# A change to a kernel

A Trainium2 kernel in raw Bass. Each change is traced through the code before it is run; then its result is given, and at the end why.

## The inputs

From the reference program:

~~~python
D_MODEL = 1024
BATCH = 1
SEQ = 256
DEPTH = 2
D_FF = 2816
RET_HEADS = 4
RET_QK_DIM = 128
RET_V_DIM = 128
RET_CHUNK = 128
MLA_HEADS = 8
MLA_NOPE = 64
MLA_ROPE = 32
MLA_V = 64
Q_LORA = 256
KV_LORA = 128
Q_BLOCK = 128
ROPE_THETA = 10000.0
EPS = 1e-6
RET_Q_W = RET_HEADS * RET_QK_DIM
RET_V_W = RET_HEADS * RET_V_DIM
IN_SPLITS = [RET_Q_W, RET_Q_W, RET_V_W, RET_V_W, Q_LORA, KV_LORA, MLA_ROPE]
IN_WIDTH = sum(IN_SPLITS)
IN_OFFSETS = list(np.cumsum(IN_SPLITS)[:-1])
MIX_WIDTH = RET_HEADS * RET_V_DIM + MLA_HEADS * MLA_V
DEPTH_2 = 1
GRID_W = 64
ATTN_HEADS = 8
ATTN_KV_HEADS = 2
GQA_GROUP = ATTN_HEADS // ATTN_KV_HEADS
HEAD_DIM = 64
ROPE_AXIS_DIM = HEAD_DIM // 2
HGRN_HEADS = 4
HGRN_DK = 128
HGRN_DV = 128
HGRN_CHUNK = 32
HGRN_SCALE = HGRN_DK ** -0.5
N_GROUPS = 4
EXPERTS_PER_GROUP = 8
N_EXPERTS = N_GROUPS * EXPERTS_PER_GROUP
TOP_K = 2
D_EXPERT = 512
ATTN_Q_W = ATTN_HEADS * HEAD_DIM
ATTN_KV_W = ATTN_KV_HEADS * HEAD_DIM
HGRN_K_W = HGRN_HEADS * HGRN_DK
def setup_inputs(seed=0):
    out = dict(first_inputs(seed))
    for name, value in second_inputs(seed + 1).items():
        if name != "x":
            out[name + "_2"] = value
    return out
def setup_inputs(seed=0):
    import zlib
    import numpy as np
    out = dict(_drawn_inputs(seed))
    spreads = {}
    factors = {'ret_head_norm': 3.318,
     'q_lat_norm': 7.483,
     'kv_lat_norm': 6.282,
     'qn_nope': 5.081,
     'qn_rope': 8.0,
     'kn_nope': 8.0,
     'kn_rope': 8.0,
     'g_mix_2': 3.902,
     'q_norm_2': 8.0,
     'k_norm_2': 8.0,
     'hgrn_norm_2': 18.97,
     'lb_fwd_2': 3.49,
     'lb_bwd_2': 3.903,
     'b_router_group_2': 30.456,
     'b_router_expert_2': 64.0,
     'g_ffn_2': 8.0,
     'w_router_group_2': 3.465,
     'w_router_expert_2': 3.402,
     'w_exp_gate_2': 3.228,
     'w_exp_up_2': 3.019,
     'w_exp_down_2': 3.013}
    for name, (base, spread) in spreads.items():
        noise = np.random.default_rng([zlib.crc32(name.encode()), seed]).standard_normal(out[name].shape)
        drawn = base * np.exp(spread * noise) if base else spread * noise
        out[name] = __import__('jax').numpy.asarray(drawn.astype(out[name].dtype))
    for name, factor in factors.items():
        out[name] = (out[name] * factor).astype(out[name].dtype)
    return out
~~~

## The kernel

This version passes the check below. Parts that the changes do not touch are left out, as marked.

~~~python
import math
from contextlib import ExitStack
import numpy as np
import concourse.bass as bass
from concourse import mybir
ACT = mybir.ActivationFunctionType
ALU = mybir.AluOpType
F32 = mybir.dt.float32
F32R = mybir.dt.float32r
I32 = mybir.dt.int32
AX = mybir.AxisListType.X
P = 128
D = 1024
S = 256
T = S // P
KC = D // P
# ... lines 17 to 21 left out
HALF = 1024
# ... lines 23 to 27 left out
QD = NOPE + ROPE
# ... lines 29 to 32 left out
GH, GD, GC = 4, 128, 32
NCH = S // GC
CPT = P // GC
BATCH_MIX2 = 10
MID_ROOTS = 6
NG, EG, NE, FE = 4, 8, 32, 512
BS = 32
Q = P // BS
MAXB = 2 * S // BS + NE
FK = FE // P
# ... lines 43 to 48 stand in the diff
    m, c = np.arange(P)[:, None, None], np.arange(S)[None, None, :]
    rel = (c - m).astype(np.float64)
    decay = np.where(rel >= 0, np.exp(np.maximum(rel, 0) * lg[None, :, None]), 0.0) * RD ** -0.5
    keep = np.where(np.arange(P)[:, None] >= np.arange(P)[None, :], 0.0, -1e30)
    mask = np.concatenate([keep, np.zeros((P, P)), keep], axis=1)
    inv = [1.0 / (np.float32(10000.0) ** (np.arange(0, d, 2, dtype=np.float32) / np.float32(d))) for d in (RD, ROPE)]
    freq = np.broadcast_to(np.concatenate(inv).astype(np.float32), (P, NF))
    ids = [np.repeat(np.arange(S // 64), 64), np.tile(np.arange(64), S // 64)]
    fr = np.float32(10000.0) ** (-np.arange(0, AD // 2, 2, dtype=np.float32) / np.float32(AD // 2))
    angle = np.concatenate([i.astype(np.float32)[:, None] * fr for i in ids], axis=1)
    axial = np.stack([np.cos(angle), np.sin(angle)]).reshape(2, T, P, AD // 2).transpose(2, 0, 1, 3)
    same = np.arange(P)[:, None] // GC == np.arange(P)[None, :] // GC
    later = np.arange(P)[None, :] >= np.arange(P)[:, None]
    reach = np.stack([same & later, same & later.T], axis=1).astype(np.int32)
    carry = np.broadcast_to((np.arange(HALF) % GC != 0).astype(np.float32), (P, HALF))
    p, k = np.arange(P)[:, None], np.arange(MAXB + 1)[None, :]
    slots = p % BS + BS * k
    ids = np.arange(NE)[None, :]
    parts = [ids - 64, BS * k, slots, BS * np.arange(1, S // BS)[None, :], ids]
    route = np.concatenate([np.broadcast_to(w, (P, w.shape[1])) for w in parts], axis=1).astype(np.float32)
    before = np.triu(np.ones((P, P)), 1)
    square = np.concatenate([before, np.ones((P, P))], axis=1).astype(np.float32)
    return {"route": np.ascontiguousarray(route), "square": square, "axial": np.ascontiguousarray(axial.astype(np.float32)), "reach": reach, "carry": np.ascontiguousarray(carry),
            "ident": np.eye(P, dtype=np.float32), "decay": decay.astype(np.float32),
            "causal": mask.astype(np.float32), "freq": np.ascontiguousarray(freq)}
TWO_PI = (6.28125, 1.9350051879882812e-3, 3.019916050561733e-7)
PI_BELOW = 3.1415925
def program(nc, a, out, stages):
    with ExitStack() as ctx:
# ... lines 78 to 83 left out
        def at(name, shape, kb, dt=F32):
            return nc.alloc_sbuf_tensor_at(name, shape, dt, offset=base + int(kb * KB))
        raw = at("raw", [P, 2, 3, 2 * HALF], 0)
        whi = at("whi", [P, SLOTS, HALF], 48, F32R)
        wlo = at("wlo", [P, SLOTS, HALF], 72, F32R)
        x = at("x", [P, T, D], 96)
        xn = at("xn", [P, T, D], 104)
        hboth = at("hboth", [P, KC, 2, S], 112, F32R)
        hhi, hlo = hboth[:, :, 0, :], hboth[:, :, 1, :]
        gain = at("gain", [P, D], 108)
# ... lines 94 to 96 left out
        gcols = at("gcols", [P, len(NORMS), KC], 207)
# ... lines 98 to 122 left out
        qkT = [at(f"qkT{o}", [P, RH, S], kb) for o, kb in enumerate((170, 104))]
# ... lines 124 to 138 left out
        state = [[at(f"state{d}{s_}", [P, GH * GD], kb + 16 * d if s_ < 6 else 172 + 2 * d)
                  for s_, kb in enumerate((128, 130, 136, 138, 140, 142, 0))] for d in range(2)]
# ... lines 141 to 143 left out
        carry = at("carry", [P, HALF], 172)
# ... lines 145 to 163 left out
        a_pT = [at(f"a_pT{j}", [P, AKV, 2 * S], kb) for j, kb in enumerate((176, 180, 184, 168))]
        gate = [at(f"gate{c}", [P, T, 512], kb) for c, kb in enumerate((160, 164, 132, 140))]
# ... lines 166 to 174 left out
        sin_m = at("sin_m", [P, T, ROPE // 2], 199.125)
        g_ret = at("g_ret", [P, RH * RD], 199.25)
        g_lat = at("g_lat", [P, LAT], 201.25)
        g_q = at("g_q", [P, ROPE], 202.75)
        g_k = at("g_k", [P, ROPE], 203.125)
        small = at("small", [P, 6, 64], 203.5)
        gate_b = at("gate_b", [P, 2, S], 150)
# ... lines 182 to 189 stand in the diff
        logits = at("logits", [P, T, LOGITS], 120)
        pick = at("pick", [P, T, 2, NE], 120.5)
        both = at("both", [P, T, NE], 122)
        place = at("place", [P, T, 2, NE], 122.25)
        e8 = at("e8", [P, T, NE], 122.75)
        g4 = at("g4", [P, T, 6, NG], 123)
        x8 = at("x8", [P, T, 6, EG], 123.25)
        blocks = at("blocks", [P, 3, NE], 123.75)
        fcum = at("fcum", [P, NE + 1], 125)
        cum = at("cum", [P, NE + 1], 124.25, I32)
        one = at("one", [P, T, 12], 124.5)
        diag = at("diag", [P, 8, P], 194.75)
        y_sb = at("y_sb", [P, D // Q], 206)
        h_e = at("h_e", [P, KC, BS], 121)
        e_th = at("e_th", [P, FE // Q], 202.25)
        e_sg = at("e_sg", [P, FE // Q], 202.75)
        e_hid = at("e_hid", [P, FE // Q], 126)
        e_hidT = at("e_hidT", [P, FK, BS], 126.5)
        take = at("take", [P, T, BS], 125.75)
        logitsT = at("logitsT", [P, S], 127)
        logits_odd = at("logits_odd", [P, S], 202.25)
        hits = at("hits", [P, 2 * T, BS], 125.25)
        w_router = at("w_router", [P, KC, LOGITS], 200)
        b_router = at("b_router", [P, LOGITS], 201.25)
        route = at("route", [P, 2 * NE + 2 * (MAXB + 1) + S // BS - 1], 192.5)
# ... lines 215 to 218 left out
        rel = at("rel", [P, 2 * T, MAXB + 1], 201.4375)
# ... lines 220 to 233 left out
        consts_loaded = sem("consts_loaded")
# ... lines 235 to 354 left out
        gu_landed = [sem(f"gu_landed{e}") for e in range(RING)]
        gu_rest_landed = [sem(f"gu_rest_landed{e}") for e in range(RING)]
        gu_half_done = sem("gu_half_done")
        down_landed = [sem(f"down_landed{e}") for e in range(RING)]
# ... lines 359 to 368 left out
        ydown_done = sem("ydown_done")
# ... lines 370 to 393 left out
        def turned(i):
            return KC * i
# ... lines 396 to 415 left out
        def mid_jobs(l):
            w, uq, ukv, wo = a["w_in"], a["w_uq"], a["w_ukv"], a["w_o"]
            jobs = []
            def rows_of(c0, n):
                for k in range(2):
                    jobs.append((w[l, k * 512:(k + 1) * 512, c0:c0 + n].rearrange("(k p) n -> p k n", p=P), 2 * n))
# ... lines 422 to 429 left out
            for k in (2, 3, 0, 1):
                jobs.append((wo[l, k * S:(k + 1) * S, :].rearrange("(k p) (c n) -> p c k n", p=P, n=512), HALF))
            return jobs
        def mix2_jobs():
            w, wa, wh, wo = (a[n + "_2"] for n in ("w_in", "w_attn_branch", "w_hgrn_branch", "w_out"))
            jobs = []
            for c0, n in [(1280, 512), (1792, 512), (768, 512), (2304, 512), (0, 512), (2816, 512), (512, 256),
                          (3328, 512), (3840, 512), (4352, 512), (4864, 512)]:
                for k in range(2):
                    jobs.append((w[0, k * 512:(k + 1) * 512, c0:c0 + n].rearrange("(k p) n -> p k n", p=P), 2 * n))
            for ww in (wh, wa):
                for c in range(2):
                    jobs.append((ww[0, :, c * 512:(c + 1) * 512].rearrange("(k p) n -> p k n", p=P), HALF))
            for k in range(2):
                for c in range(2):
                    jobs.append((wo[0, k * 512:(k + 1) * 512, c * 512:(c + 1) * 512].rearrange("(k p) n -> p k n", p=P), HALF))
# ... lines 446 to 453 left out
        def landed_view(par, st, job, half):
            r = raw[:, par, job % 3, :]
            if st[0] == "ffn":
                if job < 2:
                    return r.rearrange("p (k f) -> p k f", f=2 * P)[:, :, half * P:(half + 1) * P]
                return r[:, half * HALF:(half + 1) * HALF]
# ... lines 460 to 472 left out
        def _(sp):
# ... lines 474 to 477 left out
            def load_constants():
                sp.dma_start(decay[:], a["decay"]).then_inc(consts_loaded, 16)
                sp.dma_start(causal[:], a["causal"]).then_inc(consts_loaded, 16)
            def ffn_batch(i, par, cols, wait):
                _, l, n = plan[i][0]
                wg, wu, wd = (a[f"ffn{n}_w_{w}"] for w in ("gate", "up", "down"))
                for j in range(3):
                    if wait is not None:
                        sp.wait_ge(lo_ready, wait[j])
                    if j < 2:
                        src = (wg, wu)[j][l, :, bass.ds(cols * 2 * P, 2 * P)].rearrange("(k p) f -> p k f", p=P)
                        dst = raw[:, par, j, :].rearrange("p (k f) -> p k f", f=2 * P)
                    else:
                        src = wd[l, bass.ds(cols * 2 * P, 2 * P), :].rearrange("(h p) n -> p h n", p=P)
                        dst = raw[:, par, j, :].rearrange("p (h n) -> p h n", n=D)
                    sp.dma_start(dst, src).then_inc(raw_landed[par][j], 16)
            def mid_batch(i, k, wait):
                par = (plan[i][1] + k) % 2
                for j in range(3):
                    if wait is not None:
                        sp.wait_ge(lo_ready, wait[j])
                    src, n = (mid_jobs(plan[i][0][1]) if plan[i][0][0] == "mid" else mix2_jobs())[3 * k + j]
                    dst = raw[:, par, j, 0:2 * n]
                    if len(src.shape) == 3:
                        dst = dst.rearrange("p (k n) -> p k n", n=src.shape[2])
                    if len(src.shape) == 4:
                        dst = dst.rearrange("p (c k n) -> p c k n", c=src.shape[1], n=src.shape[3])
                    sp.dma_start(dst, src).then_inc(raw_landed[par][j], 16)
            for i, (st, b, m) in enumerate(plan):
                before = [None if i == 0 else last_use(i - 1, batches(i - 1) - 2 + k) for k in range(2)]
                if st[0] == "ffn":
# ... lines 509 to 512 left out
                        load_constants()
                    with sp.Fori(0, 4) as r:
                        for k in range(2):
                            ffn_batch(i, (b + 3 + k) % 2, r * 2 + (3 + k), [w + r * 12 for w in last_use(i, k + 1)])
                else:
                    for k in range(batches(i)):
                        mid_batch(i, k, before[k] if k < 2 else last_use(i, k - 2))
# ... lines 520 to 535 stand in the diff
                st, b, m = plan[last]
# ... lines 537 to 556 stand in the diff
                piece(jobs - 6)
                sp.wait_ge(mh_ready, 2)
                sp.wait_ge(ptr_ready, 8 * kinds("mid") + 6)
                kept_part(0, kept_landed)
                piece(jobs - 5)
                sp.wait_ge(ptr_ready, 8 * kinds("mid") + 8)
# ... lines 563 to 569 stand in the diff
                gate_up_part(2, 2, 4, 5, consts_loaded)
                sp.wait_ge(yt_ready, 6)
                gate_up_part(2, 2, 1, 2, consts_loaded)
                piece(jobs - 3)
                sp.wait_ge(merged_ready, 4)
                gate_up_part(2, 2, 5, 6, gu_rest_landed[2])
                sp.wait_ge(yt_ready, 8)
                gate_up_part(2, 2, 2, 4, gu_landed[2])
                sp.wait_ge(split_used, OPEN + mid_pos(last, jobs - 3, 0) + 1)
                gate_up_part(1, 1, 0, 2, consts_loaded)
                gate_up_part(1, 1, 6, 8, consts_loaded)
                piece(jobs - 2)
                piece(jobs - 1)
# ... lines 583 to 589 stand in the diff
                sp.wait_ge(xn_ready, T)
                sp.wait_ge(logits_done, 4)
                kept_part(2, kept_landed)
                sp.wait_ge(cum_ready, 1)
                for j in range(RING):
# ... lines 595 to 611 stand in the diff
                        sp.wait_ge(x_ready, 4 * len(stages) - 2 * (T - 1 - t))
                    elif h == 0:
                        sp.wait_ge(x_ready, 4 * len(plan) + t + 1)
                    else:
                        sp.wait_ge(xn_ready, 2 * T + t + 1)
                    sp.dma_start(out[0, t * P:(t + 1) * P, h * 512:(h + 1) * 512],
                                 (xn if moe else x)[:, t, h * 512:(h + 1) * 512]).then_inc(stored, 16)
            sp.wait_ge(stored, 32 * T)
        @block.gpsimd
        def _(gp):
# ... lines 622 to 624 left out
            def rsqrt(w, y=r, c0=0):
                means[0] += 1
                gp.wait_ge(mean_ready, means[0])
                nc.gpsimd.tensor_tensor(y[:, 0:w], small[:, 1, c0:c0 + w], minus_half[:, 0:w], ALU.pow).then_inc(root_ready, 1)
# ... lines 629 to 633 left out
            for i, (st, b, m) in enumerate(plan):
                if st[0] == "mix2":
                    gp.wait_ge(x_ready, 4 * (i - 1))
                    for dst, src in [(axial[:], a["axial"]), (lb_in[:], a["lb_cols"]), (carry[:], a["carry"]), (reach[:], a["reach"]),
# ... lines 638 to 640 left out
                        gp.dma_start(dst, src).then_inc(m2_loaded, 16)
# ... lines 642 to 646 left out
                    for e in range(2):
                        weights = g_64[:, e, :].rearrange("p (o d s) -> p o d s", o=1, s=2)
                        for c, (o, k) in enumerate([(0, 0), (1, 1), (1, 0), (0, 1)]):
# ... lines 650 to 655 left out
                if st[0] == "mid":
                    if last_mid is not None:
# ... lines 658 to 662 left out
                    for dst, src in [
# ... lines 664 to 666 left out
                    ]:
                        gp.dma_start(dst, src.broadcast_to([P, dst.shape[1]])).then_inc(mgain_loaded, 16)
                    for o, name in enumerate(("qn_nope", "kn_nope")):
# ... lines 670 to 673 left out
                    for o, turn in enumerate((cos_m, sin_m)):
# ... lines 675 to 698 left out
            if moe:
                gp.wait_ge(msc_ready, MH * kinds("mid") + 8)
                for dst, src in [
# ... lines 702 to 705 left out
                ]:
                    gp.dma_start(dst, src).then_inc(tables_loaded, 16)
                gp.wait_ge(yt_ready, 4)
                gp.dma_start(gain[:], a["g_ffn_2"][0:1, :].broadcast_to([P, D])).then_inc(tables_loaded, 16)
                rsqrt(T, nr[:, 0, :])
        @block.scalar
        def _(act):
            def split_hi(st, par, value, job, half, m, slot, inc=1):
                act.wait_ge(raw_landed[par][job % 3], value)
                if not (isinstance(m, int) and m < SLOTS):
# ... lines 716 to 718 left out
            def norm_columns(i):
                if i == 0:
                    act.wait_ge(rest_loaded, 32)
                for k in range(KC):
# ... lines 723 to 732 left out
            def first_splits(i):
                st, b, m = plan[i]
                for o, (job, half) in enumerate([(0, 0), (1, 0), (0, 1), (1, 1)]):
                    split_hi(st, b % 2, batch_value(b, 0), job, half, first4(m)[o], first4(m)[o], 2 if o == 1 else 1)
            def ffn(i):
# ... lines 738 to 742 left out
                def window(c, o, r, last=False):
# ... lines 744 to 752 left out
                    for j in range(2):
                        split_hi(plan[i + 1][0] if last else st, (b + k + 1) % 2, batch_value(b + k + 1, r),
# ... lines 755 to 759 left out
                with act.Fori(0, 5) as r:
                    for o in range(4):
                        window(r * 4 + o, o, r)
                for o in (20, 21):
                    window(o, o, 0, last=True)
            def splitter(i):
                st, b, m = plan[i]
                done = [0]
                def splits(upto):
                    for o in range(done[0], upto + 1):
# ... lines 770 to 775 left out
                    done[0] = upto + 1
                return splits
            def mixer(i):
# ... lines 779 to 783 left out
                def turned_heads(o, t):
                    if o:
                        act.wait_ge(gkq_ready, 2 * z + 2)
                    for hh in range(2):
                        act.wait_ge(mtr_ready, 8 * z + 4 * o + 2 * t + hh + 1)
                        dst = (qfT, kfT)[o][0:QD, 4 * hh:4 * hh + 4, t * P:(t + 1) * P]
                        src = bank[(4, 6)[t] + hh][0:QD, :].rearrange("p (h c) -> p h c", c=P)
                        if o:
                            ins = nc.scalar.activation(dst, src, ACT.Identity, scale=gkq[0:QD, 2:3])
                        else:
                            ins = nc.scalar.activation(dst, src, ACT.Copy)
# ... lines 795 to 894 left out
            def mixer2(i):
# ... lines 896 to 899 left out
                def per_head(out, in_, scale, bias, func, d, ready):
                    for h in range(GH):
                        ins = nc.scalar.activation(out[:, h, :], in_[:, h, :], func, bias=bias[:, d, h:h + 1],
                                                   scale=scale if isinstance(scale, float) else scale[:, d, h:h + 1])
# ... lines 904 to 913 left out
                def factors(d):
# ... lines 915 to 920 left out
                    last = GC - 1 if d == 0 else 0
                    nc.scalar.activation(dec[:, d, :, :], g_l[d][:].rearrange("p h (n c) -> p h n c", c=GC)[:, :, :, last],
# ... lines 923 to 946 left out
                def high(g, k0, k1, cols, src):
                    act.wait_ge(yt_ready, g + 1)
                    nc.scalar.activation(hhi[:, k0:k1, cols], src[:].rearrange("p (k c) -> p k c", k=k1 - k0), ACT.Copy).then_inc(yhi_ready, 1)
# ... lines 950 to 1044 left out
            def experts(i):
# ... lines 1046 to 1077 left out
                total = act.value_load(cum[0:1, NE:NE + 1], min_val=NE, max_val=MAXB)
                with act.Fori(0, total) as k:
                    act.wait_ge(gu_done, k + 1)
                    nc.scalar.activation(e_th[:], bank[4][:, 0:P], ACT.Tanh, scale=0.5).then_inc(eth_ready, 1)
                    act.wait_ge(ydown_done, k + 1)
                    nc.scalar.activation(y_sb[:], bank[5][:, 0:D // Q], ACT.Copy).then_inc(y_copied, 1)
# ... lines 1084 to 1093 left out
            for i, (st, b, m) in enumerate(plan):
# ... lines 1095 to 1107 left out
        def _(dve):
# ... lines 1109 to 1120 left out
            def first_splits(i, part):
                st, b, m = plan[i]
                for o, (job, half) in list(enumerate([(0, 0), (1, 0), (0, 1), (1, 1)]))[part]:
# ... lines 1124 to 1143 left out
            def mean_eps(c0, c1, n):
                return nc.vector.tensor_scalar(small[:, 1, c0:c1], small[:, 0, c0:c1], 1.0 / n, EPS, ALU.mult, ALU.add)
            def norm_columns(i):
                if i == 0:
                    dve.wait_ge(rest_loaded, 32)
                for k in range(KC):
# ... lines 1150 to 1153 left out
            def norm_mean(i):
                dve.wait_ge(squares_ready, 2 * i + 2)
                root([mean_eps(0, T, D)])
# ... lines 1157 to 1173 left out
            def update_row(i, scale, t):
                for h in range(2):
                    result(i, t, h)
                    by = nr[:, scale, t:t + 1] if isinstance(scale, int) else scale
# ... lines 1178 to 1183 left out
            def ffn(i):
# ... lines 1185 to 1188 left out
                def window(c, o, last=False):
# ... lines 1190 to 1208 left out
                    for j in range(2):
                        split_lo(plan[i + 1][0] if last else st, (b + k + 1) % 2, j, o % 2,
# ... lines 1211 to 1214 left out
                with dve.Fori(0, 5) as r:
                    for o in range(4):
                        window(r * 4 + o, o)
                for o in (20, 21):
                    window(o, o, last=True)
                update_x(i, 1)
            def splitter(i):
                st, b, m = plan[i]
                done = [0]
                def splits(upto):
                    for o in range(done[0], upto + 1):
# ... lines 1226 to 1231 left out
                    done[0] = upto + 1
                return splits
            def sum_squares(c0, src, n):
                return nc.vector.tensor_reduce(small[:, 0, c0:c0 + n], src, AX, ALU.add)
            def mixer(i):
# ... lines 1237 to 1254 left out
                def per_head(c0, n):
                    return r[:, c0:c0 + n].rearrange("p (g o) -> p g o", o=1)
# ... lines 1257 to 1298 left out
                for t in range(T):
                    for o, (c0, c1) in enumerate([(0, S), (S, LAT)]):
                        nc.vector.scalar_tensor_tensor(latn[:, t, c0:c1], b4[:, t, c0:c1],
                                                       r[:, 2 * o + t:2 * o + t + 1], g_lat[:, c0:c1],
# ... lines 1303 to 1409 left out
            def mixer2(i):
# ... lines 1411 to 1445 left out
                def state_exponents(d):
                    last = GC - 1 if d == 0 else 0
                    dve.wait_ge(t2_ready, 3 * d + 2)
                    nc.vector.tensor_tensor(chunks(g_z[d]), column(g_l[d], last), chunks(g_z[d]), ALU.subtract).then_inc(t2_ready, 1)
                def weigh(d):
# ... lines 1451 to 1455 left out
                    for n, (h0, h1) in enumerate(halves(d)):
# ... lines 1457 to 1503 left out
                def low(g, k0, k1, cols, src):
                    dve.wait_ge(yhi_ready, g + 1)
                    nc.vector.tensor_tensor(hlo[:, k0:k1, cols], src[:].rearrange("p (k c) -> p k c", k=k1 - k0),
                                            hhi[:, k0:k1, cols].bitcast(F32), ALU.subtract).then_inc(ylo_ready, 1)
# ... lines 1508 to 1645 left out
                nc.vector.tensor_tensor(w_router[:], w_router[:], gcols[:, i + 1, :].rearrange("p (k o) -> p k o", o=1).broadcast_to([P, KC, LOGITS]),
# ... lines 1647 to 1654 left out
            def experts(i):
                low = route[:, 0:NE]
                c = NE
                first_slot = route[:, c:c + MAXB + 1]
                c += MAXB + 1
                slot_of = route[:, c:c + MAXB + 1]
                c += MAXB + 1
                c += S // BS - 1
# ... lines 1663 to 1676 left out
                root([mean_eps(0, T, D)])
# ... lines 1678 to 1691 left out
                V.memset(cum[:, 0:1].bitcast(F32), 0.0)
# ... lines 1693 to 1726 left out
                V.tensor_tensor(hits[:, 0:T, :], iota.rearrange("p (o s) -> p o s", o=1).broadcast_to([P, T, BS]),
                                before_me[:, :, 0:1].broadcast_to([P, T, BS]), ALU.is_equal).then_inc(take_step, 1)
                dve.wait_ge(take_step, 1)
                V.tensor_tensor(take[:], hits[:, 0:T, :], both[:, :, 0:1].broadcast_to([P, T, BS]), ALU.mult).then_inc(take_ready, 1)
                dve.wait_ge(counts_done, 2)
                link(V.tensor_scalar(blocks[:, 0, :], bank[7][:, 0:NE], 1.0, (BS - 1) / 2, ALU.max, ALU.add))
                link(V.tensor_scalar(blocks[:, 1, :], blocks[:, 0, :], 1.0 / BS, ROUNDER, ALU.mult, ALU.add))
                link(V.tensor_tensor_scan(fcum[:, 1:NE + 1], blocks[:, 1, :], blocks[:, 2, :], 0.0, ALU.add, ALU.subtract))
                V.tensor_copy(cum[:, 1:NE + 1], fcum[:, 1:NE + 1]).then_inc(cum_ready, 1)
                def slots_to_columns(value_):
                    dve.wait_ge(gathered, value_)
                    V.transpose(h_e[:].rearrange("p k s -> p (k s)"), bank[6][:, 0:D // Q]).then_inc(he_ready, 1)
                slots_to_columns(1)
                first_block = fcum[:, 0:NE].rearrange("p (o n) -> p o n", o=1).broadcast_to([P, T, NE])
                link(V.scalar_tensor_tensor(e8[:], first_block, float(BS), bank[5][:, 0:T * NE].rearrange("p (t n) -> p t n", t=T),
# ... lines 1742 to 1744 left out
                link(V.tensor_tensor(rel[:].rearrange("p (t e) m -> p t e m", e=2),
                                     one[:, :, 2:4].rearrange("p t (e o) -> p t e o", o=1).broadcast_to([P, T, 2, MAXB + 1]),
                                     first_slot.rearrange("p (a o m) -> p a o m", a=1, o=1).broadcast_to([P, T, 2, MAXB + 1]), ALU.subtract))
                def tokens_to_slots(kk, value_):
                    V.tensor_tensor(hits[:], iota.rearrange("p (o s) -> p o s", o=1).broadcast_to([P, 2 * T, BS]),
                                    rel[:, :, kk].broadcast_to([P, 2 * T, BS]), ALU.is_equal).then_inc(take_step, 1)
# ... lines 1751 to 1753 left out
                for v, col in enumerate((2, 3)):
# ... lines 1755 to 1757 left out
                total = dve.value_load(cum[0:1, NE:NE + 1], min_val=NE, max_val=MAXB)
                with dve.Fori(0, total) as k:
                    tokens_to_slots(bass.ds(k + 1, 1), k + 2)
# ... lines 1761 to 1769 left out
                    V.scalar_tensor_tensor(give[:], rows4[:, 0, :], slot_of[:, bass.ds(k, 1)], rows4[:, 2, :], ALU.is_equal, ALU.mult)
                    V.scalar_tensor_tensor(give2[:], rows4[:, 1, :], slot_of[:, bass.ds(k, 1)], rows4[:, 3, :],
# ... lines 1772 to 1794 left out
            for i, (st, b, m) in enumerate(plan):
# ... lines 1796 to 1814 left out
        def _(pe):
            def three(o, sh, sl, mh, ml, first, last, shared=False):
                nc.tensor.matmul(o, sh, mh, start=first, stop=False, skip_group_check=shared)
                nc.tensor.matmul(o, sh, ml, start=False, stop=False, skip_group_check=shared)
                return nc.tensor.matmul(o, sl, mh, start=False, stop=last, skip_group_check=shared)
# ... lines 1820 to 1840 left out
            def ffn(i):
# ... lines 1842 to 1847 left out
                def low_products(out_, wl, mm, used):
                    pe.wait_ge(lo_ready, mm + 1)
                    for k in range(KC):
                        ins = nc.tensor.matmul(out_[:, 0:S], wl[:, k, :], hhi[:, k, :], start=False, stop=k == KC - 1,
                                               skip_group_check=True)
                    ins.then_inc(split_used, used)
                def gate_up(o, mg, mu, sg_, su_, scale=False):
                    for e, (mm, slot) in enumerate([(mg, sg_), (mu, su_)]):
                        wh, wl = parts(slot)
                        out_ = (G_, U_)[e][o % 2]
                        if scale and e == 0:
                            row_scale(i)
                        pe.wait_ge(lo_ready, mm + 1)
                        for k in range(KC):
                            high_product(out_, wh, k)
                        low_products(out_, wl, mm, 1)
                def first_gate_up(mg, mu):
                    gate, up = ((G_[0], *parts(mg), mg, 1), (U_[0], *parts(mu), mu, 2))
                    for both in ([(gate,), (up,)] if i == 0 else [(gate, up)]):
                        for _, _, _, mm, _ in both:
                            pe.wait_ge(hi_ready, mm + 1)
                        for k in range(KC):
# ... lines 1870 to 1872 left out
                    for out_, _, wl, mm, used in (gate, up):
                        low_products(out_, wl, mm, used)
                def down(c, o, mm, slot, first, last, used=1):
                    pe.wait_ge(lo_ready, mm + 1)
                    pe.wait_ge(actlo_ready, base + c + 1)
                    wh, wl = whi[:, slot % SLOTS, :], wlo[:, slot % SLOTS, :]
                    for t in range(T):
                        for h in range(2):
                            ins = three(Y[2 * t + h][:], act_hi[:, o % 2, t * P:(t + 1) * P],
                                        act_lo[:, o % 2, t * P:(t + 1) * P],
                                        wh[:, h * 512:(h + 1) * 512], wl[:, h * 512:(h + 1) * 512], first, last)
                            if last:
                                ins.then_inc(y_ready, 1)
                    if not last:
                        ins.then_inc(split_used, used)
                f4 = first4(m)
                first_gate_up(f4[0], f4[1])
                gate_up(1, f4[2], f4[3], f4[2], f4[3], scale=True)
                def chunk(c, o, first=False):
                    down(c, o, m + 3 * c, m + 3 * o, first, False)
                    gate_up(o, m + 3 * c + 1, m + 3 * c + 2, m + 3 * o + 1, m + 3 * o + 2)
                chunk(0, 0, True)
                chunk(1, 1)
                with pe.Fori(0, 9) as r:
                    for o in range(2, 4):
                        chunk(r * 2 + o, o)
                down(20, 20, m + 60, m + 60, False, False)
                down(21, 21, m + 63, m + 63, False, True)
            def mixer(i):
                st, b, m = plan[i]
                z = kind_index(i)
                def use(ins, job, half):
                    last = (job, half) == (3 * batches(i) - 1, 1)
                    ins.then_inc(y_ready if last else split_used, 2 if (job, half) == (1, 0) else 1)
# ... lines 1907 to 1910 left out
                def linear(jobs, outs, n, part=slice(0, 4)):
                    every = [(0, 0), (1, 0), (0, 1), (1, 1)] if jobs[0] == 0 else [(j, h) for j in jobs for h in range(2)]
                    for e, (job, half) in list(enumerate(every))[part]:
# ... lines 1914 to 1963 left out
                def out_columns(job, half, sh, sl, k0, first):
                    wh, wl = split_parts(job, half, 512)
                    for kk in range(2):
                        pe.wait_ge(ymlo_ready, 4 * z + k0 + kk + 1)
                        for t in range(T):
                            c = slice(t * P, (t + 1) * P)
                            ins = three(Y[2 * t + half][:], sh[:, k0 + kk, c], sl[:, k0 + kk, c], wh[:, kk, :], wl[:, kk, :],
                                        first and kk == 0, False, True)
# ... lines 1972 to 2080 left out
            def mixer2(i):
                st, b, m = plan[i]
                def use(ins, job, half):
                    last = (job, half) == (3 * batches(i) - 1, 1)
                    ins.then_inc(y_ready if last else split_used, 2 if (job, half) == (1, 0) else 1)
# ... lines 2086 to 2091 left out
                def linear(jobs, outs, n, k0=0, part=slice(0, 4), shared=False, end=True):
                    every = halves_of(jobs)
                    for e, (job, half) in list(enumerate(every))[part]:
                        wh, wl = split_parts(job, half, n)
                        for kk in range(2):
                            k = k0 + 4 * (job - jobs[0]) + 2 * half + kk
# ... lines 2098 to 2103 left out
                def linear_columns(jobs, banks):
                    for e, (job, half) in enumerate(halves_of(jobs)):
# ... lines 2106 to 2163 left out
                def turn_heads():
                    pe.wait_ge(aqk_ready, 2)
                    for g, parts in enumerate((((4, 0), (0, 1)), ((1, 0), (2, 1)), ((3, 0),))):
# ... lines 2167 to 2252 left out
                linear((22,), [bank[6 + t][:] for t in range(T)], 512, k0=4)
                turn_weights(2)
                linear((23,), [bank[t][:] for t in range(T)], 512, k0=4, part=slice(0, 1))
                turn_weights(3)
                linear((23,), [bank[t][:] for t in range(T)], 512, k0=4, part=slice(1, 2))
# ... lines 2258 to 2277 left out
                linear((26,), (Y[0][:], Y[2][:]), 512, k0=4, end=False)
                turn_rows(merged[1], merged_ready, 3, bank[6:8])
                linear((27,), (Y[1][:], Y[3][:]), 512, k0=4, end=False)
# ... lines 2281 to 2296 left out
            def experts(i):
# ... lines 2298 to 2304 left out
                for t in range(T):
# ... lines 2306 to 2310 left out
                    for k in range(KC):
                        o = 64 * (k % 2)
                        ins = nc.tensor.matmul(bank[6 + t][o:o + LOGITS, 0:P], w_router[:, k, :], hcol[:, k, t * P:(t + 1) * P],
                                               start=k < 2, stop=k >= KC - 2, tile_position=(0, o))
# ... lines 2315 to 2325 left out
                def scatter(part, last):
                    for t, q_ in (((0, 0), (0, 2), (1, 1), (1, 3)), ((0, 1), (0, 3), (1, 0), (1, 2)))[part]:
                        rows_ = slice(BS * q_, BS * (q_ + 1))
                        ins = nc.tensor.matmul(Y[2 * t + q_ // 2][:, (q_ % 2) * S:(q_ % 2 + 1) * S], give[rows_, t * P:(t + 1) * P],
                                               y_sb[rows_, :], start=False, stop=last, tile_position=(BS * q_, 0),
                                               skip_group_check=True)
                        if last:
# ... lines 2333 to 2346 left out
                def gather():
                    for t in range(T):
                        for q_ in range(Q):
                            ins = nc.tensor.matmul(bank[6][BS * q_:BS * (q_ + 1), 0:D // Q], take[:, t, :],
                                                   xn[:, t, q_ * (D // Q):(q_ + 1) * (D // Q)], start=t == 0, stop=t == 1,
                                                   tile_position=(0, BS * q_))
# ... lines 2353 to 2358 left out
                pe.wait_ge(consts_loaded, 32 + 16 * 9)
                def scatter_and_gather(k):
                    pe.wait_ge(give_ready, k + 1)
                    pe.wait_ge(y_copied, k + 1)
                    scatter(0, False).then_inc(half_given, 1)
                    pe.wait_ge(take_ready, k + 2)
                    gather()
                    pe.wait_ge(half_given, k + 1)
                    scatter(1, False).then_inc(given, 1)
                def ring_gu(j):
# ... lines 2369 to 2375 stand in the diff
                    pe.wait_ge(*gu_has)
# ... lines 2377 to 2384 stand in the diff
                                                   start=c == 0, stop=c == KC - 1, tile_position=(0, BS * q_))
                    ins.then_inc(gu_done, 1)
                    if first:
                        pe.wait_ge(expout_ready, T + 3)
                        rows(0)
# ... lines 2390 to 2400 stand in the diff
                            pe.wait_ge(last_landed, 16)
                        for q_ in range(Q):
                            ins = nc.tensor.matmul(bank[5][BS * q_:BS * (q_ + 1), 0:D // Q], e_hidT[:, c, :],
# ... lines 2404 to 2431 stand in the diff
                scatter(0, False).then_inc(half_given, 1)
                pe.wait_ge(half_given, total + 1)
                scatter(1, True)
            pe.wait_ge(fills_ready, 1)
            ones_ = hboth[:, 0, :, :].rearrange("p e c -> p (e c)").bitcast(F32)
            keep_busy(bank[1][:, 0:S], ones_[:, 0:P], ones_[:, 0:S], 4)
            pe.wait_ge(x_loaded, 32)
            nc.tensor.transpose(bank[0][:, 0:P], ident[:], ident[:]).then_inc(split_used, OPEN)
            for i, (st, b, m) in enumerate(plan):
# ... lines 2441 to 2447 left out
def kernel(**inputs):
    import concourse.bacc as bacc
    from concourse.bass_utils import run_bass_kernel_spmd
    packed = ("w_exp_gate_2", "w_exp_up_2", "w_exp_down_2", "w_router_group_2", "w_router_expert_2")
    arrays = {k: np.ascontiguousarray(v) for k, v in inputs.items() if not k.startswith("lb_") and k not in packed}
    arrays["positions"] = np.ascontiguousarray(np.asarray(inputs["positions"])[0].reshape(T, P).T)
    bounds = np.stack([np.asarray(inputs["lb_fwd_2"]), np.asarray(inputs["lb_bwd_2"])])
# ... lines 2455 to 2462 stand in the diff
    heads = np.asarray(inputs["w_attn_branch_2"]).reshape(1, AKV, AH // AKV, AD, D)
    arrays["w_attn_branch_2"] = np.ascontiguousarray(heads.transpose(0, 2, 1, 3, 4).reshape(1, AH * AD, D))
    arrays["gcols"] = np.ascontiguousarray(norms.reshape(len(NORMS), KC, P).transpose(2, 0, 1))
    arrays.update(constants())
    nc = bacc.Bacc("TRN2", target_bir_lowering=False, num_devices=1)
    aps = {k: nc.dram_tensor(f"in_{k}", v.shape, mybir.dt.from_np(v.dtype), kind="ExternalInput").ap() for k, v in arrays.items()}
    out = nc.dram_tensor("out", (1, S, D), F32, kind="ExternalOutput").ap()
    program(nc, aps, out, STAGES)
    r = run_bass_kernel_spmd(nc, [{f"in_{k}": v for k, v in arrays.items()}], core_ids=[0])
    return r.results[0]["out"]
~~~

## The check

Each version is built for the chip and then run in the instruction-level simulator with its race detector on. The run must end, and the outputs must be finite and agree with the reference within bounds. A version can fail by a data race, a semaphore race, a deadlock, NaN or inf, wrong values, a read of memory that it has not written, or a refusal by the build. The simulator fills memory that was never written with NaN and refuses most reads of bytes that still belong to an earlier tile.

## Change 1, to the kernel above

~~~diff
--- before.py
+++ after.py
@@ -43,6 +43,7 @@
 LOGITS = NG + NE
 RING = 3
 KEPT = 3
+GU = 2 * KC * FE
 NORMS = ("ffn1_norm", "mix_norm", "ffn2_norm", "ffn1_norm", "mix_norm", "ffn2_norm", "g_mix_2", "g_ffn_2")
 def constants():
     lg = np.log(1.0 - 2.0 ** (-5.0 - np.arange(RH, dtype=np.float64)))
@@ -182,8 +183,9 @@
         up_b = at("up_b", [P, 2, S], 152)
         gate_s = at("gate_s", [P, 2, S], 154)
         up_s = at("up_s", [P, 2, S], 156)
-        expert_gu = [at(f"expert_gu{e}", [P, KC, Q, 2 * P], kb) for e, kb in enumerate((0, 48, 144))]
-        expert_dn = [at(f"expert_dn{e}", [P, FK, D], kb + 32) for e, kb in enumerate((0, 48, 144))]
+        home = [at(f"home{e}", [P, GU + FK * D], kb) for e, kb in enumerate((0, 48, 144))]
+        expert_gu = [home[j][:, 0:GU].rearrange("p (k q n) -> p k q n", k=KC, q=Q) for j in range(RING)]
+        expert_dn = [home[j - 1][:, GU:GU + FK * D].rearrange("p (k n) -> p k n", k=FK) for j in range(RING)]
         kept_gu = [at(f"kept_gu{n}", [P, w, Q, 2 * P], kb) for n, (w, kb) in enumerate([(2, 128), (2, 136), (2, 96), (2, 112)])]
         hcol = at("hcol", [P, KC, S], 112)
         sink = at("sink", [P, D], 194.75)
@@ -520,16 +522,19 @@
                         if i == k == 0:
                             load_constants()
             def gate_up(e, j, used):
-                src = a["exp_gu"][bass.ds(e, 1), :, :].rearrange("e p n -> p (e n)")
+                src = a["exp_w"][bass.ds(e, 1), :, 0:GU].rearrange("e p n -> p (e n)")
                 dst = expert_gu[j][:].rearrange("p k q n -> p (k q n)")
                 n = KC * Q * P
                 sp.wait_ge(gu_half_done, used)
                 sp.dma_start(dst[:, 0:n], src[:, 0:n]).then_inc(gu_landed[j], 16)
                 sp.wait_ge(gu_done, used)
                 sp.dma_start(dst[:, n:2 * n], src[:, n:2 * n]).then_inc(gu_rest_landed[j], 16)
+            def whole_expert(e, j, used):
+                sp.wait_ge(ydown_done, used)
+                sp.dma_start(home[j][:], a["exp_w"][bass.ds(e, 1), :, :].rearrange("e p n -> p (e n)")).then_inc(gu_landed[j], 16)
             def down(e, j, used):
                 sp.wait_ge(ydown_done, used)
-                src = a["exp_dn"][bass.ds(e, 1), :, :].rearrange("e p n -> p (e n)")
+                src = a["exp_w"][bass.ds(e, 1), :, GU:GU + FK * D].rearrange("e p n -> p (e n)")
                 sp.dma_start(expert_dn[j][:].rearrange("p k n -> p (k n)"), src).then_inc(down_landed[j], 16)
             if moe:
                 last = len(plan) - 1
@@ -537,20 +542,19 @@
                 def piece(job):
                     n = 3 * ((b + job // 3) % 2) + job % 3
                     sp.wait_ge(lo_ready, mid_pos(last, job, 1) + 1)
-                    t, name, o, done = (expert_gu[0], "exp_gu", n, gu_landed[0]) if n < 4 else (expert_dn[0], "exp_dn", n - 4, down_landed[0])
+                    t, e, c0, done = (expert_gu[0], 0, n * 2 * HALF, gu_landed[0]) if n < 4 else (expert_dn[1], 1, (n - 4) * 2 * HALF, down_landed[1])
                     dst = t[:].rearrange("p k q n -> p (k q n)") if n < 4 else t[:].rearrange("p k n -> p (k n)")
-                    c = slice(o * 2 * HALF, (o + 1) * 2 * HALF)
-                    sp.dma_start(dst[:, c], a[name][0, :, c]).then_inc(
-                        done if o == 0 else gu_rest_landed[0] if n == 2 else consts_loaded, 16)
+                    sp.dma_start(dst[:, c0:c0 + 2 * HALF], a["exp_w"][e, :, n * 2 * HALF:(n + 1) * 2 * HALF]).then_inc(
+                        done if c0 == 0 else gu_rest_landed[0] if n == 2 else consts_loaded, 16)
                 def down_part(e, j):
-                    src = a["exp_dn"][e:e + 1, :, :].rearrange("e p n -> p (e n)")
+                    src = a["exp_w"][e:e + 1, :, GU:GU + FK * D].rearrange("e p n -> p (e n)")
                     sp.dma_start(expert_dn[j][:].rearrange("p k n -> p (k n)"), src).then_inc(down_landed[j], 16)
                 def kept_part(n, done):
                     c = slice(n * 4 * Q * P, (n + 1) * 4 * Q * P)
-                    sp.dma_start(kept_gu[n][:].rearrange("p k q n -> p (k q n)"), a["exp_gu"][KEPT, :, c]).then_inc(done, 16)
+                    sp.dma_start(kept_gu[n][:].rearrange("p k q n -> p (k q n)"), a["exp_w"][KEPT, :, c]).then_inc(done, 16)
                 def gate_up_part(e, j, k0, k1, done):
                     c = slice(k0 * 2 * Q * P, k1 * 2 * Q * P)
-                    sp.dma_start(expert_gu[j][:, k0:k1].rearrange("p k q n -> p (k q n)"), a["exp_gu"][e, :, c]).then_inc(done, 16)
+                    sp.dma_start(expert_gu[j][:, k0:k1].rearrange("p k q n -> p (k q n)"), a["exp_w"][e, :, c]).then_inc(done, 16)
                 jobs = 3 * batches(last)
                 sp.wait_ge(yt_ready, 2)
                 gate_up_part(2, 2, 0, 1, consts_loaded)
@@ -563,7 +567,7 @@
                 sp.wait_ge(mh_ready, 4)
                 kept_part(1, kept_landed)
                 sp.wait_ge(yt_ready, 4)
-                down_part(2, 2)
+                down_part(0, 0)
                 gate_up_part(2, 2, 6, 8, consts_loaded)
                 piece(jobs - 4)
                 sp.wait_ge(merged_ready, 2)
@@ -583,7 +587,7 @@
                 sp.wait_ge(y_ready, ends_of(last + 1))
                 gate_up_part(1, 1, 2, 4, gu_landed[1])
                 gate_up_part(1, 1, 4, 6, gu_rest_landed[1])
-                down_part(1, 1)
+                down_part(2, 2)
                 sp.wait_ge(logits_done, 2)
                 kept_part(3, kept_landed)
                 sp.wait_ge(squares_ready, 2 * (last + 1) + 2)
@@ -595,17 +599,16 @@
                     used = sp.value_load(cum[0:1, j + 1:j + 2], min_val=1, max_val=MAXB)
                     gate_up(KEPT + 1 + j, j, used)
                     down(KEPT + j, j, used)
+                down(2 * RING, 0, sp.value_load(cum[0:1, KEPT + 1:KEPT + 2], min_val=1, max_val=MAXB))
                 with sp.Fori(1, NE // RING - 1) as r:
                     for j in range(RING):
-                        down(r * RING + (KEPT + j), j, sp.value_load(cum[0:1, bass.ds(r * RING + (1 + j), 1)], min_val=1, max_val=MAXB))
-                        gate_up(r * RING + (KEPT + 1 + j), j, sp.value_load(cum[0:1, bass.ds(r * RING + (2 + j), 1)], min_val=1, max_val=MAXB))
+                        whole_expert(r * RING + (KEPT + 1 + j), j, sp.value_load(cum[0:1, bass.ds(r * RING + (2 + j), 1)], min_val=1, max_val=MAXB))
                 used = sp.value_load(cum[0:1, NE - 3:NE - 2], min_val=1, max_val=MAXB)
-                down(NE - 2, 0, sp.value_load(cum[0:1, NE - 4:NE - 3], min_val=1, max_val=MAXB))
                 gate_up(NE - 1, 0, used)
                 sp.wait_ge(ydown_done, used)
                 for c0, c1, landed in ((0, FK - 1, down_landed[1]), (FK - 1, FK, last_landed)):
                     sp.dma_start(expert_dn[1][:, c0:c1, :].rearrange("p k n -> p (k n)"),
-                                 a["exp_dn"][NE - 1, :, c0 * D:c1 * D]).then_inc(landed, 16)
+                                 a["exp_w"][NE - 1, :, GU + c0 * D:GU + c1 * D]).then_inc(landed, 16)
             for t in range(T):
                 for h in range(2):
                     if not moe:
@@ -2369,7 +2372,7 @@
                     return lambda c, q_: expert_gu[j][:, c, q_, :]
                 def kept_weights(c, q_):
                     return kept_gu[c // 2][:, c % 2, q_, :]
-                def block_of(k, gu, gu_has, rest_has, j, landed, between, first=False, last=False):
+                def block_of(k, gu, gu_has, rest_has, j, landed, first=False, last=False):
                     pe.wait_ge(he_ready, k + 1)
                     if last:
                         scatter_and_gather(k)
@@ -2377,8 +2380,6 @@
                     for c in range(KC):
                         if c == KC // 2:
                             ins.then_inc(gu_half_done, 1)
-                            if between:
-                                scatter_and_gather(k)
                             pe.wait_ge(*rest_has)
                         for q_ in range(Q):
                             ins = nc.tensor.matmul(bank[4][BS * q_:BS * (q_ + 1), 0:2 * P], h_e[:, c, :], gu(c, q_),
@@ -2390,11 +2391,12 @@
                         pe.wait_ge(diag_ready, 1)
                         pe.wait_ge(rows_ready, 1)
                         rows(1)
-                    if not between and not last:
+                    if not last:
                         scatter_and_gather(k)
                     if first:
                         pe.wait_ge(rows_ready, 2)
-                    pe.wait_ge(down_landed[j], landed)
+                    if landed is not None:
+                        pe.wait_ge(down_landed[j], landed)
                     pe.wait_ge(ehid_ready, k + 1)
                     for c in range(FK):
                         if last and c == FK - 1:
@@ -2404,28 +2406,30 @@
                                                    expert_dn[j][:, c, q_ * (D // Q):(q_ + 1) * (D // Q)],
                                                    start=c == 0, stop=c == FK - 1, tile_position=(0, BS * q_))
                     ins.then_inc(ydown_done, 1)
-                def expert(e, gu_fill, dn_fill, between=False, first=False, last=False):
+                def expert(e, gu_fill, dn_fill, first=False, last=False):
                     if gu_fill is None:
                         of = (kept_weights, (kept_landed, len(kept_gu) * 16), (kept_landed, len(kept_gu) * 16))
                     else:
                         g, n = gu_fill
-                        of = (ring_gu(g), (gu_landed[g], n * 16), (gu_rest_landed[g], n * 16))
+                        e_late = not isinstance(e, int) or e > KEPT
+                        of = (ring_gu(g), (gu_landed[g], n * 16), (gu_rest_landed[g], (3 if last else 2 if e_late else 1) * 16))
                     lo = pe.value_load(cum[0:1, bass.ds(e, 1)], min_val=0, max_val=MAXB)
                     hi = pe.value_load(cum[0:1, bass.ds(e + 1, 1)], min_val=1, max_val=MAXB)
                     with pe.Fori(lo, hi) as k:
-                        block_of(k, *of, dn_fill[0], dn_fill[1] * 16, between, first, last)
+                        block_of(k, *of, dn_fill[0], None if dn_fill[1] is None else dn_fill[1] * 16, first, last)
                 pe.wait_ge(cum_ready, 1)
                 for j in range(RING):
                     expert(j, (j, 1), (j, 1), first=j == 0)
                 expert(KEPT, None, (0, 2))
-                with pe.Fori(0, NE // RING - 2) as r:
+                for j in range(RING):
+                    expert(KEPT + 1 + j, (j, 2), ((j + 1) % RING, 2 + (j + 1) // RING))
+                with pe.Fori(1, NE // RING - 2) as r:
                     for j in range(RING):
-                        expert(r * RING + (KEPT + 1 + j), (j, r + 2), ((j + 1) % RING, r + (2 + (j + 1) // RING)))
+                        expert(r * RING + (KEPT + 1 + j), (j, r + 2), ((j + 1) % RING, None))
                 n = NE // RING
-                expert(NE - 4, (0, n), (1, n))
-                expert(NE - 3, (1, n), (2, n))
-                expert(NE - 2, (2, n), (0, n + 1), between=True)
-                expert(NE - 1, (0, n + 1), (1, n + 1), last=True)
+                for j in range(RING):
+                    expert(NE - 4 + j, (j, n), ((j + 1) % RING, None))
+                expert(NE - 1, (0, n + 1), (1, 3), last=True)
                 total = pe.value_load(cum[0:1, NE:NE + 1], min_val=NE, max_val=MAXB)
                 pe.wait_ge(give_ready, total + 1)
                 pe.wait_ge(y_copied, total + 1)
@@ -2455,8 +2459,8 @@
     arrays["lb_cols"] = np.ascontiguousarray(bounds.reshape(2, 2, GH, GD).transpose(3, 0, 1, 2))
     gate, up, down, group, expert = (np.asarray(inputs[k])[0] for k in packed)
     gu = np.stack([w.reshape(NE, Q, KC, BS, Q, P).transpose(0, 1, 3, 2, 4, 5) for w in (gate, up)], axis=5)
-    arrays["exp_gu"] = np.ascontiguousarray(gu.reshape(NE, P, 2 * KC * FE))
-    arrays["exp_dn"] = np.ascontiguousarray(down.reshape(NE, Q, FK, BS, D).transpose(0, 1, 3, 2, 4).reshape(NE, P, FK * D))
+    arrays["exp_w"] = np.concatenate([gu.reshape(NE, P, 2 * KC * FE),
+                                      down.reshape(NE, Q, FK, BS, D).transpose(0, 1, 3, 2, 4).reshape(NE, P, FK * D)], axis=2)
     router = np.concatenate([group, expert], axis=1)
     arrays["router"] = np.ascontiguousarray(router.reshape(KC, P, LOGITS).transpose(1, 0, 2))
     norms = np.stack([np.asarray(inputs[n])[i // 3 if i < 6 else 0] for i, n in enumerate(NORMS)])
~~~

### Trace

1. The hunks in order.
- `GU = 2 * KC * FE`. With `FE = 512` and `KC = 8` this is 8192 floats; `FK * D` is 4096.
- `home[e]` is [128, 12288] fp32 at 0, 48 and 144 KiB. `expert_gu[j]` is the head of `home[j]`, and `expert_dn[j]` is the tail of `home[j - 1]`.
- `gate_up` and `down` read `exp_w`. The new `whole_expert` waits on `ydown_done` and increments `gu_landed[j]`.
- `piece` for n ≥ 4 loads expert 1 into `expert_dn[1]`, on `down_landed[1]` where `c0 == 0`. The part helpers read `exp_w`.
- `down_part(2, 2)` becomes `(0, 0)`, and `(1, 1)` becomes `(2, 2)`.
- SP tail: `down(6, 0, cum[4])` is added, the loop uses `whole_expert`, and `down(NE - 2, ...)` is removed.
- PE: `between` is removed, the `down_landed` wait is optional, `gu_rest_landed` targets are 1, 2 or 3, and one ring trip is peeled.
- Host: `exp_w` is gate/up followed by down on axis 2.

2. Space. Each `home` is 12288 × 4 = 49152 bytes. They cover 0–48, 48–96 and 144–192 KiB, exactly the old 32 KiB plus 16 KiB pairs. `route` starts at 192.5 KiB, and `kept_gu` at 96, 112, 128 and 136 lies outside all three. `home[-1]` is `home[2]`, so `expert_dn[0]` is at 176, `[1]` at 32 and `[2]` at 80 KiB.

3. Prologue addresses. Does a renamed load land on bytes that are still live?
- `piece` n = 4, 5 writes `expert_dn[1]` at c0 = 0, 2048, which is 32–40 and 40–48 KiB, the `raw` slots n as before, behind the same `lo_ready` wait. The source columns start at 4 × 2048 = 8192 = `GU`, so this is expert 1's down weight.
- `down_part(0, 0)` after `yt_ready` 4 writes 176–192 KiB, where the old `(2, 2)` wrote.
- `down_part(2, 2)` after `y_ready` writes 80–96 KiB, where the old `(1, 1)` wrote.
Each range keeps its guarding wait; only the expert differs.

4. Prologue counts. For `piece`, `c0 == 0` holds for n = 0 and n = 4, n = 2 goes to `gu_rest_landed[0]`, and n = 1, 3, 5 go to `consts_loaded`. Adding the six `gate_up_part` loads on `consts_loaded` gives 9, matching `pe.wait_ge(consts_loaded, 32 + 16 * 9)`, which precedes all expert matmuls. Each `down_landed[j]` reaches 16 holding expert j, and `expert(j, (j, 1), (j, 1))` waits for 16. Every byte of all three `home` tensors is written under that name before its first read.

5. Slot rule. For e ≥ 4 PE reads gate/up from slot j = (e − 4) % 3 and down from `expert_dn[(j + 1) % 3]`, which is the tail of `home[j]`. One whole row of `exp_w` in `home[j]` therefore serves both reads, with down at column 8192 on both sides.

6. Experts 3 to 6. `down(3 + j, j, cum[j + 1])` waits until expert j, the last reader of `expert_dn[j]`, has finished, and brings `down_landed[j]` to 32. `down(6, 0, cum[4])` waits for the end of expert 3 and brings `down_landed[0]` to 48. PE waits: expert 3 on (0, 32), expert 4 on (1, 32), expert 5 on (2, 32), expert 6 on (0, 48), since `2 + 3 // 3 = 3`. `gu_landed[j]` and `gu_rest_landed[j]` stand at 32 for experts 4 to 6, and `e > KEPT` gives the target 32. All figures agree.

7. The SP loop runs r = 1..8, experts 7 to 30. The wait is `cum[3r + 2 + j]` = `cum[e − 2]`, the end of expert e − 3.
- r = 1, j = 0: expert 7 into `home[0]` after `cum[5]`; it held expert 4's gate/up and down. `gu_landed[0]` = 48.
- r = 1, j = 2: expert 9 into `home[2]` after `cum[7]`; it held expert 6 in both parts. The earlier DMAs there were awaited by PE in expert 6.
- r = 4, j = 1: expert 17 after `cum[15]`, `gu_landed[1]` = 96.
- r = 8, j = 2: expert 30 after `cum[28]`, `gu_landed[2]` = 160.
PE's loop r = 1..7 covers experts 7 to 27 with target (r + 2) × 16, and experts 28 to 30 use n = 10, target 160. These match.

8. Does `ydown_done` alone protect the gate/up half from the overwrite? It rides on the last down matmul. The Trainium skill, "TensorE: Matmul & The Clock Gate", states that matmuls end in program order. There is also a chain: ACT waits on `gu_done`, and PE waits on `ehid_ready` k + 1 before the down matmuls; the DVE link between them is left out. The in-order completion is enough to close it.

9. The dropped `down_landed` wait for experts 7 to 30. `pe.wait_ge(*gu_has)` comes before the gate/up and down matmuls of each block, and one DMA carries both parts. The Trainium skill, "DMA: Bandwidth & Descriptors", says the full 16 means all data has landed, and warns against two DMAs in flight on one semaphore. A `whole_expert` DMA on `gu_landed[j]` is issued only after `ydown_done` of the expert that waited for the previous value, and expert 31's after `gu_half_done` of expert 28, which follows that expert's own wait. That wait always executes, because `max(count, 1) + 15.5` over 32 rounds to at least one block. One DMA is in flight per semaphore, so no wait can be met early.

10. Expert 31. `gate_up(31, 0, cum[29])` writes the first half of the head after `gu_half_done` and the second after `gu_done` of expert 28, while expert 28's down matmuls read columns 8192 onward, which are disjoint. `gu_landed[0]` becomes 176 = (n + 1) × 16. `gu_rest_landed[0]` goes 16, 32, 48, and `last` asks for 48. Expert 28's wait for 32 precedes its `gu_done`. The tail is loaded after `ydown_done` ≥ `cum[29]`; `down_landed[1]` goes 16, 32, 48, and `(1, 3)` asks for 48. `last_landed` is untouched. The removed `down(30, 0)` is replaced by the r = 8 load.

11. Deadlock. SP blocks on `cum[4]` having issued `down(3, 0)` and the kept parts, so expert 3 can end. It blocks on `cum[5]` having issued both parts of expert 4. Every later wait concerns an expert three behind, already issued. The last waits on `cum[29]` need only the r = 8, j = 0 load. No cycle forms.

12. Removal of `between`. Expert 30 now calls `scatter_and_gather(k)` after `gu_done`, still once per block, so `half_given` and `given` keep their counts. Its waits `give_ready` k + 1, `y_copied` k + 1 and `take_ready` k + 2 are now reached later in the block, and all precede `ehid_ready` as for the other experts; a later wait on a rising count is met no less surely.

13. Legality. The new DMA is a plain fp32 copy from SP over 128 partitions with contiguous rows of 49152 bytes, under 64 KiB and far below the descriptor limit. The largest index is e = 30, and `cum` index 28 of 33. Matmul operands remain slices along the free dimension. PE now has 14 `expert` bodies in place of 11, each with two `value_load` calls; the register budget is not in the printed lines, and the Trainium skill does not say.

14. Weighing. No miscount, overlap or cycle was found. The riskiest new access is the whole overwrite of `home[j]`, closed on the write side by `sp.wait_ge(ydown_done, used)` with `cum[e − 2]` and on the read side by `pe.wait_ge(*gu_has)`. A build refusal over registers remains possible but is unsupported by the code. The version is expected to pass.

Verdict before the run: it passes the check (chance of passing: 88 in 100).

### Result

The version passed the check.

## Why change 1 passed

A near version read memory that it had not written, or went out of bounds:

~~~text
RuntimeError: Attempt to read data for sbuf tensor expert_gu0_175 (id: 132) accessed memory that's potentially conflicting with
  - home0_181 (line 86, 
~~~

From that version to this one:

~~~diff
--- before.py
+++ after.py
@@ -184,7 +184,7 @@
         gate_s = at("gate_s", [P, 2, S], 154)
         up_s = at("up_s", [P, 2, S], 156)
-        expert_gu = [at(f"expert_gu{e}", [P, KC, Q, 2 * P], kb) for e, kb in enumerate((0, 48, 144))]
-        expert_dn = [at(f"expert_dn{e}", [P, FK, D], kb + 32) for e, kb in enumerate((144, 0, 48))]
         home = [at(f"home{e}", [P, GU + FK * D], kb) for e, kb in enumerate((0, 48, 144))]
+        expert_gu = [home[j][:, 0:GU].rearrange("p (k q n) -> p k q n", k=KC, q=Q) for j in range(RING)]
+        expert_dn = [home[j - 1][:, GU:GU + FK * D].rearrange("p (k n) -> p k n", k=FK) for j in range(RING)]
         kept_gu = [at(f"kept_gu{n}", [P, w, Q, 2 * P], kb) for n, (w, kb) in enumerate([(2, 128), (2, 136), (2, 96), (2, 112)])]
         hcol = at("hcol", [P, KC, S], 112)
~~~

The place most exposed is `whole_expert`, which refills a ring slot with one DMA written through `home[j][:]`, while PE reads the same bytes as `gu(c, q_)` and `expert_dn[j][...]`. In this version both names are slices of one tensor: `expert_gu = [home[j][:, 0:GU]...]` and `expert_dn = [home[j - 1][:, GU:GU + FK * D]...]`. Writer and reader are therefore the same allocation.

The near version allocated `expert_gu{e}` and `expert_dn{e}` with `at(...)` as tensors of their own, on top of `home{e}`. The addresses were identical: heads at 0, 48 and 144 KiB, tails at 176, 32 and 80 KiB. The message names the pair: a read of `expert_gu0_175` conflicting with `home0_181`. It does not name the instruction; likely it is the first gate/up matmul of expert 7, after the first `whole_expert` load into `home[0]`.

The deciding rule comes from the message and the check's description: the simulator refuses most reads under one tensor of bytes last written under another. With the same bytes and, outside the hunk, the same waits, that refusal concerns naming, likely not data; the chip was not run. Order is kept by `sp.wait_ge(ydown_done, used)` at `cum[e - 2]` before the overwrite and `pe.wait_ge(*gu_has)` before the reads.

The trace in hindsight. Steps 2, 4 and 5 decided it: `expert_gu[j]` and `expert_dn[j]` were taken as head and tail of `home`, written under that name before the first read. Steps 7 to 10 closed the ordering, and their semaphore values hold on recount.

Step 8 noted a left-out DVE link and closed on matmul completion order. Step 9's one-block minimum rested on `ROUNDER` and `blocks[:, 2, :]`, whose lines are left out. Step 12 relied on unprinted DVE waits behind `give_ready` and `take_ready`. The pass settles the register doubt of step 13 for the build, and those counts in the simulator only.

To carry over. When one DMA replaces separate loads into adjacent SBUF tensors placed by hand, check that every reader uses a slice of the tensor that DMA writes and not a second allocation at the same address. Then check that the single landing semaphore is awaited before both parts are read.
